# A change to a kernel

A Trainium2 kernel in raw Bass. Each change is traced through the code before it is run; then its result is given, and at the end why.

## The inputs

From the reference program:

~~~python
D_MODEL = 1024
BATCH = 1
SEQ = 1024
DEPTH = 1
CHUNK = 64
POOL_WINDOWS = (2, 4, 8, 16)
POOL_GROUP = 64
D_POOL = POOL_GROUP * len(POOL_WINDOWS)
N_HEADS = 8
HEAD_DIM = 64
D_ATTN = N_HEADS * HEAD_DIM
N_PREV_CHUNKS = 8
BAND = (N_PREV_CHUNKS + 1) * CHUNK
REL_CLIP = 128
N_REL = 2 * REL_CLIP + 1
D_CONV = 256
CONV_WIDTH = 31
D_FF = 4 * D_MODEL
N_BRANCH = 3
IN_SIZES = (D_POOL, D_ATTN, D_ATTN, D_ATTN, 2 * D_CONV, N_BRANCH * D_MODEL)
IN_SPLITS = tuple(int(v) for v in np.cumsum(IN_SIZES)[:-1])
D_IN = int(sum(IN_SIZES))
ALPHA = (2.0 * DEPTH) ** 0.25
BETA = (8.0 * DEPTH) ** -0.25
LN_EPS = 1e-5
NEG_INF = -1e30
kernel_name = "hybrid_chunk_causal_pool_attn_conv_block"
_drawn_inputs = setup_inputs
def setup_inputs(seed: int = 0) -> dict:
    key = jax.random.key(seed)
    ks = jax.random.split(key, 26)
    L, D = DEPTH, D_MODEL
    def nrm(k, shape, scale):
        return jax.random.normal(k, shape, jnp.float32) * scale
    return {
        'x': nrm(ks[0], (BATCH, SEQ, D), 1.0),
        'c': nrm(ks[1], (BATCH, D), 1.0),
        'w_ada': nrm(ks[2], (L, D, 6 * D), 0.5 * D ** -0.5),
        'b_ada': nrm(ks[3], (L, 6 * D), 0.02),
        'w_in': nrm(ks[4], (L, D, D_IN), D ** -0.5),
        'b_gate': nrm(ks[5], (L, N_BRANCH * D), 0.1),
        'w_pool': nrm(ks[6], (L, len(POOL_WINDOWS), POOL_GROUP, POOL_GROUP), POOL_GROUP ** -0.5),
        'pool_scale': 1.0 + nrm(ks[7], (L, D_POOL), 0.1),
        'rel_bias': nrm(ks[8], (L, N_HEADS, N_REL), 0.1),
        'conv_w': nrm(ks[9], (L, CONV_WIDTH, D_CONV), CONV_WIDTH ** -0.5),
        'conv_b': nrm(ks[10], (L, D_CONV), 0.02),
        'conv_ln_g': 1.0 + nrm(ks[11], (L, D_CONV), 0.05),
        'conv_ln_b': nrm(ks[12], (L, D_CONV), 0.02),
        'w_br_pool': nrm(ks[13], (L, D_POOL, D), BETA * D_POOL ** -0.5),
        'w_br_attn': nrm(ks[14], (L, D_ATTN, D), BETA * D_ATTN ** -0.5),
        'w_br_conv': nrm(ks[15], (L, D_CONV, D), BETA * D_CONV ** -0.5),
        'w_o': nrm(ks[16], (L, D, D), BETA * D ** -0.5),
        'ln_mix_g': 1.0 + nrm(ks[17], (L, D), 0.05),
        'ln_mix_b': nrm(ks[18], (L, D), 0.02),
        'w_ff1': nrm(ks[19], (L, D, D_FF), D ** -0.5),
        'b_ff1': nrm(ks[20], (L, D_FF), 0.02),
        'w_ff2': nrm(ks[21], (L, D_FF, D), BETA * D_FF ** -0.5),
        'b_ff2': nrm(ks[22], (L, D), 0.02),
        'ln_ff_g': 1.0 + nrm(ks[23], (L, D), 0.05),
        'ln_ff_b': nrm(ks[24], (L, D), 0.02),
    }
def setup_inputs(seed=0):
    import zlib
    import numpy as np
    out = dict(_drawn_inputs(seed))
    spreads = {}
    factors = {'b_ada': 3.627,
     'b_gate': 8.0,
     'pool_scale': 8.0,
     'rel_bias': 31.624,
     'conv_b': 8.0,
     'conv_ln_g': 34.385,
     'conv_ln_b': 64.0,
     'w_br_attn': 3.407,
     'ln_mix_b': 2.924,
     'b_ff1': 8.0,
     'b_ff2': 8.0,
     'ln_ff_b': 2.849}
    for name, (base, spread) in spreads.items():
        noise = np.random.default_rng([zlib.crc32(name.encode()), seed]).standard_normal(out[name].shape)
        drawn = base * np.exp(spread * noise) if base else spread * noise
        out[name] = __import__('jax').numpy.asarray(drawn.astype(out[name].dtype))
    for name, factor in factors.items():
        out[name] = (out[name] * factor).astype(out[name].dtype)
    return out
~~~

## The kernel

This version passes the check below. Parts that the changes do not touch are left out, as marked.

~~~python
import concourse.bass as bass
from concourse import mybir
from contextlib import ExitStack
SEQ = 1024
D = 1024
P = 128
KT = D // P
ST = SEQ // P
HALF = 512
D_POOL, D_ATTN, D_CONV = 256, 512, 256
CHUNK, N_PREV = 64, 8
HEADS, HEAD_DIM = 8, 64
# ... lines 13 to 16 left out
D_FF = 4 * D
# ... lines 18 to 26 left out
C_GATE = C_CONV + 2 * D_CONV
R_ADA, R_GATE, R_FF1 = 0, 48, 72
R_CONVB, R_CLNG, R_CLNB, R_PSC = 104, 106, 108, 110
ROWS_A, ROWS_C = 112, 2 * TAPS
N_P1 = 6
N_GATE0 = N_P1 + 3 * PAIRS
N_FF0 = N_GATE0 + 4 * KT
PLAIN = 4
FF_BLOCKS = D_FF // P
FF_PAIRS = FF_BLOCKS // 2
FIRST_PAIR = PLAIN // 2
PRODUCTS = 7
RAWS = 4
SLOTS = 8
# ... lines 41 to 46 left out
def trunk_layer(nc, x, c, w_ada, b_ada, w_in, b_gate, w_pool, pool_scale, rel_bias, conv_w, conv_b,
# ... lines 48 to 51 left out
    KB = 1024
    base = (nc.sbuf_base + 63) // 64 * 64
    top = nc.sbuf_usable_end
    def at(name, shape, dt, offset):
        size = 4
        for n in shape[1:]:
            size *= n
        assert base + offset + size <= top, (name, base + offset + size - top)
        return nc.alloc_sbuf_tensor_at(name, shape, dt, offset=base + offset)
    act_hi = at("act_hi", [P, KT, SEQ], f32r, 0)
    act_lo = at("act_lo", [P, KT, SEQ], f32r, 32 * KB)
    mid = at("mid", [P, KT, SEQ], f32, 64 * KB)
    w_raw = [at(f"w_raw{i}", [P, KT, P], f32, (96 + 4 * i) * KB) for i in range(2)]
    w_hi = [at(f"w_hi{i}", [P, KT, P], f32r, (104 + 4 * i) * KB) for i in range(2)]
    w_lo = [at(f"w_lo{i}", [P, KT, P], f32r, (112 + 4 * i) * KB) for i in range(2)]
    X = 120 * KB
# ... lines 68 to 85 left out
    h_pad = at("h_pad", [P, 2, PAD + SEQ], f32, X + 83 * KB + 512)
    z_pool = mid[:, 0:2, :]
    w_pool_bd = at("w_pool_bd", [P, 2, P], f32, X + 92 * KB)
    sq = at("sq", [P, 2, SEQ], f32, X + 64 * KB)
    conv_sig = [at(f"conv_sig{i}", [P, SEQ], f32, X + (72 + 4 * i) * KB) for i in range(2)]
    conv_std = conv_sig[1]
    br_hi = at("br_hi", [P, KT, SEQ], f32r, X)
    br_lo = at("br_lo", [P, KT, SEQ], f32r, X + 32 * KB)
# ... lines 94 to 99 stand in the diff
    tmp = [at(f"tmp{i}", [P, D], f32, X + (84 + 4 * i) * KB) for i in range(2)]
    mix_tmp = [at(f"mix_tmp{i}", [P, D], f32, (96 + 4 * i) * KB) for i in range(2)]
    gate_mix = at("gate_mix", [P, D], f32, X + 92 * KB)
# ... lines 103 to 109 stand in the diff
    set_hi = [at(f"set_hi{i}", [P, PRODUCTS, KT // 2, P], f32r, (64 + 28 * i) * KB) for i in range(2)]
    set_lo = [at(f"set_lo{i}", [P, PRODUCTS, KT // 2, P], f32r, (78 + 28 * i) * KB) for i in range(2)]
    pair_raw = [at(f"pair_raw{i}", [P, KT, 2 * P], f32, X + (80 - 8 * i) * KB) for i in range(2)]
    s_raw = at("s_raw", [P, 4, KT // 2, P], f32, X + 64 * KB)
    p1_copy, u2, u3, u4 = (at(n, [P, HALF], f32, X + (48 + 2 * i) * KB)
                           for i, n in enumerate(("p1_copy", "u2", "u3", "u4")))
    h_buf = [at(f"h_buf{i}", [P, 2, SEQ], f32, X + (88 - 32 * i) * KB) for i in range(2)]
# ... lines 117 to 138 left out
    cols = little("cols", [P, ROWS_A + ROWS_C])
# ... lines 140 to 148 left out
    bn = little("bn", [P, 12])
    mean_var = little("mean_var", [P, ST, 2])
    rstd = little("rstd", [P, ST])
# ... lines 152 to 157 stand in the diff
    out_rows = out[0].rearrange("(t p) d -> t p d", p=P)
    ada_view = w_ada[0].rearrange("(p k) n -> p k n", k=8)
    win_view = w_in[0].rearrange("(k p) n -> p k n", p=P)
    resid_rows = resid_dram.rearrange("(t p) d -> t p d", p=P)
    wff1_view = w_ff1[0].rearrange("(k p) n -> p k n", p=P)
# ... lines 163 to 165 left out
    def win_col(n):
# ... lines 167 to 170 left out
        pair, part = divmod(n - N_P1, 3)
# ... lines 172 to 174 left out
    with ExitStack() as ctx:
        ps = ctx.enter_context(nc.psum_tensor("ps", [P, 8, HALF], f32))
        def sem(name):
            return ctx.enter_context(nc.semaphore(name))
        def banks(b, n=2):
            return ps[:, b:b + n, :].rearrange("p b n -> p (b n)")
        def f(ap):
            return ap.bitcast(f32)
# ... lines 183 to 185 left out
        w_arrived = [sem(f"w_arrived{i}") for i in range(2)]
        pool_w_in, rel_in, rel_stored = sem("pool_w_in"), sem("rel_in"), sem("rel_stored")
        bias_in = [sem(f"bias_in{i}") for i in range(2)]
        row_in = [sem(f"row_in{i}") for i in range(2)]
# ... lines 190 to 198 left out
        w_hi_done, w_lo_done = sem("w_hi_done"), sem("w_lo_done")
        row_hi_done, row_lo_done = sem("row_hi_done"), sem("row_lo_done")
# ... lines 201 to 220 left out
        centred1, x2_end_done = sem("centred1"), sem("x2_end_done")
        mg_hi_done, mg_lo_done = sem("mg_hi_done"), sem("mg_lo_done")
        mix_done, mix_free, res_done, x1_done = sem("mix_done"), sem("mix_free"), sem("res_done"), sem("x1_done")
        x2t_done, x2_tmp_done, x2_hi_done, x2_lo_done = (
            sem("x2t_done"), sem("x2_tmp_done"), sem("x2_hi_done"), sem("x2_lo_done"))
        ff2b_scaled, x1_scaled, mix_scaled, y_scaled = (
            sem("ff2b_scaled"), sem("x1_scaled"), sem("mix_scaled"), sem("y_scaled"))
# ... lines 228 to 235 stand in the diff
        pair_relu, pair_sq = sem("pair_relu"), sem("pair_sq")
        k_in = [sem(f"k_in{i}") for i in range(RAWS)]
# ... lines 238 to 244 left out
        def block_used(n):
            if n < N_P1:
                return z_done, 8 + n + 1
            pair, part = divmod(n - N_P1, 3)
            return h_done, 6 * pair + 2 * part + 2
        W0_GATES = 16 * N_GATE0 // 2
        LAST = KT - 1
        N_LAST = N_GATE0 + 4 * LAST
        W0_LAST = [W0_GATES + 32 * LAST, W0_GATES + 64 * LAST]
# ... lines 254 to 259 stand in the diff
            return 3 * (p - FIRST_PAIR + 1)
        def prods_before(p):
            return PRODUCTS * (p - FIRST_PAIR)
        def posts_before(p):
            return PRODUCTS * (p - FIRST_PAIR)
        def h_before(p):
            return 2 * (p - FIRST_PAIR)
# ... lines 267 to 289 left out
        def _(sp):
            def load_block(n):
                if n >= 2:
                    sp.wait_ge(w_lo_done, n - 1)
                c0 = win_col(n)
                sp.dma_start(w_raw[n % 2][:, :, :], win_view[:, :, c0:c0 + P]).then_inc(w_arrived[n % 2], 16)
# ... lines 296 to 356 left out
            def load_branches(slot, col):
                for k0, k1, view in ((0, 2, brp_view), (2, 6, bra_view), (6, 8, brc_view)):
                    sp.dma_start(w_raw[slot][:, k0:k1, :], view[:, :, bass.ds(col, P)]).then_inc(w_arrived[slot], 16)
            sp.wait_ge(w_lo_done, N_GATE0 + 2)
            load_branches((N_GATE0 + 3) % 2, 0)
            with sp.Fori(2, KT) as j_next:
                j = j_next - 1
                first = [sp.snap(j * P + (C_GATE + b * D)) for b in range(3)]
                cut = [sp.snap(j * 4 + (N_GATE0 + b - 1)) for b in range(4)]
                for b in range(4):
                    sp.wait_ge(w_lo_done, cut[b])
                    slot = (N_GATE0 + b) % 2
                    if b < 3:
                        sp.dma_start(w_raw[slot][:, :, :], win_view[:, :, bass.ds(first[b], P)])\
                            .then_inc(w_arrived[slot], 16)
# ... lines 372 to 377 left out
            def load_row(q, src):
                sp.dma_start(row_raw[q % 2][:, :], src).then_inc(row_in[q % 2], 16)
# ... lines 380 to 382 left out
            sp.wait_ge(w_lo_done, N_LAST - 1)
            load_branches(0, LAST * P)
            for b in range(3):
                c0 = C_GATE + b * D + LAST * P
                sp.wait_ge(w_lo_done, N_LAST + b)
                sp.dma_start(w_raw[(b + 1) % 2][:, :, :], win_view[:, :, c0:c0 + P]).then_inc(w_arrived[(b + 1) % 2], 16)
            for q in range(2, KT):
                if q in (4, 7):
                    n = 0 if q == 4 else 1
                    sp.wait_ge(w_lo_done, N_FF0 + n - 1)
# ... lines 393 to 398 stand in the diff
            for i in range(ST):
                sp.wait_ge(mg_lo_done, i + 1)
# ... lines 401 to 403 left out
            def load_pair(p):
                if p < FIRST_PAIR + 2:
                    if p == FIRST_PAIR:
# ... lines 407 to 413 stand in the diff
                    .then_inc(pair_in[p % 2], 16)
            def store_plain(n):
                sp.wait_ge(sq_done, n + 1)
                sp.dma_start(h_dram[n * P:(n + 1) * P, :], h_buf[0][:, n % 2, :]).then_inc(plain_stored[n % 2], 16)
            def store_pair(p):
                for i in range(2):
                    sp.wait_ge(pair_sq, h_before(p) + 1 + i)
                    sp.dma_start(h_dram[(2 * p + i) * P:(2 * p + i + 1) * P, :], h_buf[p % 2][:, i, :])\
                        .then_inc(h_stored[p % 2], 16)
            def load_k(q):
# ... lines 424 to 440 stand in the diff
            load_pair(FIRST_PAIR + 1)
            store_plain(2)
            store_plain(3)
            for p in range(FIRST_PAIR, FF_PAIRS):
                if p + 2 < FF_PAIRS:
                    load_pair(p + 2)
                if p == FF_PAIRS - 1:
                    sp.wait_ge(set_lo_done, sets_ready(p))
                    for n in range(2):
                        sp.wait_ge(plain_stored[n], 16 * PLAIN // 2)
# ... lines 451 to 463 stand in the diff
                sp.dma_start(out_rows[t], y_tmp[t % 2][:, :]).then_inc(stored[t % 2], 16)
            for q in range(FF_BLOCKS + SLOTS, 2 * FF_BLOCKS):
                load_k(q)
# ... lines 467 to 469 left out
            for h in range(2):
                cs = slice(h * HALF, (h + 1) * HALF)
# ... lines 472 to 483 left out
        def ff_arrived(n):
            return W0_FF[n % 2] + 16 * (n // 2 + 1)
# ... lines 486 to 488 left out
        def _(pool):
# ... lines 490 to 514 left out
            def window_mean(c, half, total):
                rows = slice(64 * half, 64 * half + 64)
                first = total[rows, 0:16]
# ... lines 518 to 560 left out
            pool.wait_ge(ln_in, 32)
            for t in range(ST + 1):
                if t < ST - 1:
# ... lines 564 to 576 stand in the diff
                    nc.gpsimd.tensor_tensor(row, row, ff2_bias[:, :], ALU.add).then_inc(res_done, 1)
                    pool.wait_ge(res_done, t)
            for t in range(ST - 1):
                pool.wait_ge(y_scaled, t + 1)
                tile = y_tmp[t % 2][:, :]
                nc.gpsimd.tensor_tensor(tile, tile, ln_b2[:, :], ALU.add).then_inc(y_ready, 1)
# ... lines 583 to 598 left out
        def _(act):
            def copy(out, in_, **kw):
                return nc.scalar.activation(out, in_, ACT.Copy, **kw)
            def cut_hi(n):
                act.wait_ge(w_arrived[n % 2], arrived(n))
                if n >= 2:
                    act.wait_ge(*block_used(n - 2))
                copy(w_hi[n % 2][:, :, :], w_raw[n % 2][:, :, :]).then_inc(w_hi_done, 1)
# ... lines 607 to 642 left out
            def take_half(pair, r):
                hz = 6 * pair + r
                part, half = divmod(r, 2)
# ... lines 646 to 683 left out
            for a in range(N_STEPS + 2):
                pair, i = divmod(a, STEPS)
                if a < N_STEPS:
                    col, cs = a % (2 * STEPS), prob_cols(i)
                    act.wait_ge(biased, a + 1)
                    nc.scalar.activation(probs[a % 2][:, cs], probs[a % 2][:, cs], ACT.Exp,
                                         bias=neg_max[:, col:col + 1], scale=-1.0,
# ... lines 691 to 712 left out
                if pool_mix_unit(a) is not None:
                    t, half = divmod(pool_mix_unit(a), 2)
# ... lines 715 to 732 left out
            for t in range(2):
                act.wait_ge(cnormed, 2 if t == 1 else 1)
                nc.scalar.activation(conv_sig[t][:, :], mid[:, 6 + t, :], ACT.Sigmoid,
                                     bias=cols[:, R_CLNB + t:R_CLNB + t + 1],
# ... lines 737 to 740 left out
            def gate_sigmoid(j, b, src):
                nc.scalar.activation(gate[b][:, :], src, ACT.Sigmoid,
                                     bias=cols[:, bass.ds(j + (R_GATE + 8 * b), 1)]).then_inc(sig_done, 1)
# ... lines 744 to 754 left out
            def gate_half_step(j, b):
                act.wait_ge(g_done, j * 3 + (b + 1 - EARLY))
                if b == 0:
                    act.wait_ge(w_lo_done, j * 4 + (N_GATE0 + 2))
                gate_sigmoid(j, b, banks(2 * (b % 2)))
            def cut_hi_into(slot, count):
                act.wait_ge(w_arrived[slot], count)
                copy(w_hi[slot][:, :, :], w_raw[slot][:, :, :]).then_inc(w_hi_done, 1)
# ... lines 763 to 776 left out
            def cut_row_hi(k):
                act.wait_ge(row_in[k % 2], 16 * (k // 2 + 1))
                copy(br_hi[:, k, :], row_raw[k % 2][:, :]).then_inc(row_hi_done, 1)
            def cut_merged_hi(k):
                act.wait_ge(merged_step, 3 * (k + 1))
                copy(act_hi[:, k, :], mid[:, k, :]).then_inc(mg_hi_done, 1)
            act.wait_ge(y_done, 3 * KT)
            act.wait_ge(merged_step, 3 * LAST)
            copy(tmp[1][:, :], banks(2)).then_inc(y2_saved, 1)
# ... lines 786 to 793 left out
            cut_hi_into(0, ff_arrived(0))
# ... lines 795 to 798 left out
            gate_sigmoid(LAST, 2, banks(0))
            for k in range(1, KT):
                cut_merged_hi(k)
            cut_hi_into(1, ff_arrived(1))
# ... lines 803 to 808 stand in the diff
            def modulate(q, k_end):
                act.wait_ge(x2t_done, q + 1)
                for k in range(k_end):
                    ins = nc.scalar.activation(tmp[q % 2][:, k * P:(k + 1) * P],
                                               banks(4 + 2 * (q % 2))[:, k * P:(k + 1) * P], ACT.Identity,
                                               bias=mod[:, 24 + k:25 + k], scale=mod[:, 32 + k:33 + k])
                ins.then_inc(x2_tmp_done, 1)
            def cut_x2_hi(q):
                act.wait_ge(x2_tmp_done, q + 1)
# ... lines 818 to 823 stand in the diff
                norm(first_norm(t), t, mix_tmp[t % 2][:, :])
                if t >= 1:
# ... lines 826 to 841 left out
            act.wait_ge(x2_end_done, 1)
            cut_x2_hi(ST - 1)
            scale_residual(ST - 1)
            def finish_plain(n):
                act.wait_ge(f1_done, n + 1)
                if n == 0:
                    act.wait_ge(x2_lo_done, ST)
                    act.wait_ge(mix_free, ST)
# ... lines 850 to 856 stand in the diff
            def cut_t_hi(i, out, raw):
                act.wait_ge(t_added, i)
                copy(out, raw[:, :, :]).then_inc(t_hi_done, 1)
            def cut_set_hi(p):
                s = p % 2
                act.wait_ge(pair_in[s], 16 * ((p - FIRST_PAIR) // 2 + 1))
                if p == FIRST_PAIR:
                    act.wait_ge(spilled, 16 * ST)
                elif p == FIRST_PAIR + 1:
                    act.wait_ge(f1_done, PLAIN)
                    act.wait_ge(w_lo_done, N_FF0 + PLAIN)
                else:
                    act.wait_ge(prod_done, prods_before(p - 1))
                copy(set_hi[s][:, 0:2, :, :].rearrange("p i k n -> p (i k) n"), pair_raw[s][:, :, 0:P])\
                    .then_inc(set_hi_done, 1)
                copy(set_hi[s][:, 2, :, :], pair_raw[s][:, KT // 2:, P:2 * P]).then_inc(set_hi_done, 1)
            def cut_sums_hi(p):
                act.wait_ge(s_added, 4 * (p - FIRST_PAIR + 1))
                copy(set_hi[p % 2][:, 3:7, :, :], s_raw[:, :, :, :]).then_inc(set_hi_done, 1)
# ... lines 876 to 882 stand in the diff
            def finish_h(p, i):
                row, n = h_buf[p % 2][:, i, :], 2 * p + i
                act.wait_ge(post_done, posts_before(p) + 6 + i)
                nc.scalar.activation(row, row, ACT.Relu,
                                     bias=cols[:, R_FF1 + n:R_FF1 + n + 1]).then_inc(pair_relu, 1)
                act.wait_ge(pair_relu, h_before(p) + i + 1)
                nc.scalar.activation(row, row, ACT.Square).then_inc(pair_sq, 1)
            def cut_k_hi(q):
                s, rs = q % SLOTS, q % RAWS
                act.wait_ge(k_in[rs], 32 * (q // RAWS + 1))
                if q < SLOTS:
                    act.wait_ge(prod_done, prods_before(FF_PAIRS - 1 if q < 2 else FF_PAIRS))
                else:
                    act.wait_ge(k_used, q - SLOTS + 1)
# ... lines 897 to 914 stand in the diff
                save_first(p)
                if p + 1 < FF_PAIRS:
                    cut_sums_hi(p + 1)
# ... lines 918 to 921 left out
                if p + 1 == FF_PAIRS:
# ... lines 923 to 940 left out
        def _(dve):
# ... lines 942 to 946 left out
            def cut_lo(n):
                dve.wait_ge(w_hi_done, n + 1)
                nc.vector.tensor_tensor(w_lo[n % 2][:, :, :], w_raw[n % 2][:, :, :], f(w_hi[n % 2][:, :, :]),
                                        ALU.subtract).then_inc(w_lo_done, 1)
# ... lines 951 to 985 left out
            def gate_chunk(i):
                dve.wait_ge(reduced, i + 1)
                dve.wait_ge(ada_bias_in, 32)
                half = slice(i % 2 * HALF, i % 2 * HALF + HALF)
# ... lines 990 to 1025 left out
            def take_half_lo(pair, r):
                part, half = divmod(r, 2)
# ... lines 1028 to 1069 left out
            for a in range(N_STEPS + 1):
                pair, i = divmod(a, STEPS)
                if a < N_STEPS:
# ... lines 1073 to 1078 left out
                    bias = bias_rev[pair % 2][:, 0:width_of(i)][:, ::-1]
# ... lines 1080 to 1164 left out
            def cut_row_lo(k):
                dve.wait_ge(row_hi_done, k + 1)
                nc.vector.tensor_tensor(br_lo[:, k, :], row_raw[k % 2][:, :], f(br_hi[:, k, :]), ALU.subtract)\
                    .then_inc(row_lo_done, 1)
# ... lines 1169 to 1184 left out
            nc.vector.tensor_tensor(tmp[1][:, :], tmp[1][:, :], gate[2][:, :], ALU.mult).then_inc(y_used, 1)
# ... lines 1186 to 1189 left out
            def cut_x2(t):
                dve.wait_ge(x2_hi_done, t + 1)
                nc.vector.tensor_tensor(act_lo[:, :, t * P:(t + 1) * P],
                                        tmp[t % 2][:, :].rearrange("p (k s) -> p k s", s=P),
                                        f(act_hi[:, :, t * P:(t + 1) * P]), ALU.subtract).then_inc(x2_lo_done, 1)
# ... lines 1195 to 1197 left out
            def take_mix(t):
                dve.wait_ge(mix_done, t + 1)
                if t >= 2:
                    dve.wait_ge(x1_done, t - 1)
                nc.vector.tensor_tensor(mix_tmp[t % 2][:, :], banks(2 * (t % 2)), gate_mix[:, :], ALU.mult)\
                    .then_inc(mix_free, 1)
            def add_residual(t):
                row = mid[:, t, :]
                dve.wait_ge(mix_free, t + 1)
                dve.wait_ge(x_in[t], 32)
                link(nc.vector.scalar_tensor_tensor(out=row, in0=row, scalar=ALPHA, in1=mix_tmp[t % 2][:, :],
                                                    op0=ALU.mult, op1=ALU.add))
                stats(row, t)
            def second_stats(t):
                dve.wait_ge(x1_done, t + 1)
                stats(mid[:, t, :], t)
            for t in range(ST - 1):
                scratch = mix_tmp[t % 2][:, :]
                take_mix(t)
# ... lines 1217 to 1222 stand in the diff
                if t >= 1:
                    scale_bias(second_norm(t - 1), t - 1)
                dve.wait_ge(normed, first_norm(t) + 1)
                nc.vector.tensor_tensor(scratch, scratch, ln_g[:, :], ALU.mult).then_inc(mix_scaled, 1)
            t = ST - 1
            row = mid[:, t, :]
# ... lines 1229 to 1234 left out
            nc.vector.scalar_tensor_tensor(out=row, in0=row, scalar=mean_var[:, t, 0:1], in1=ln_g[:, :],
                                           op0=ALU.subtract, op1=ALU.mult).then_inc(centred1, 1)
# ... lines 1237 to 1239 left out
            nc.vector.scalar_tensor_tensor(out=row, in0=row, scalar=rstd[:, t:t + 1], in1=ln_b[:, :],
                                           op0=ALU.mult, op1=ALU.add).then_inc(x1_done, 1)
# ... lines 1242 to 1249 left out
            for k in range(KT // 2, KT):
                ins = nc.vector.tensor_scalar(tmp[t % 2][:, k * P:(k + 1) * P],
                                              banks(4 + 2 * (t % 2))[:, k * P:(k + 1) * P],
                                              mod[:, 32 + k:33 + k], mod[:, 24 + k:25 + k], ALU.mult, ALU.add)
# ... lines 1254 to 1279 stand in the diff
            def add_sums(p):
                s, n, lo, hi = p % 2, 4 * (p - FIRST_PAIR), slice(0, KT // 2), slice(KT // 2, KT)
                raw = pair_raw[s]
# ... lines 1283 to 1289 stand in the diff
                nc.vector.tensor_tensor(s_raw[:, 2], a11, a21, ALU.subtract).then_inc(s_added, 1)
                dve.wait_ge(s_added, n + 1)
                nc.vector.tensor_tensor(s_raw[:, 1], s_raw[:, 0], a11, ALU.subtract).then_inc(s_added, 1)
                dve.wait_ge(s_added, n + 3)
                nc.vector.tensor_tensor(s_raw[:, 3], a12, s_raw[:, 1], ALU.subtract).then_inc(s_added, 1)
            def cut_set_lo(p):
                s, n = p % 2, sets_ready(p - 1)
                dve.wait_ge(set_hi_done, n + 1)
                nc.vector.tensor_tensor(set_lo[s][:, 0:2, :, :].rearrange("p i k n -> p (i k) n"),
                                        pair_raw[s][:, :, 0:P],
                                        f(set_hi[s][:, 0:2, :, :]).rearrange("p i k n -> p (i k) n"),
                                        ALU.subtract).then_inc(set_lo_done, 1)
                dve.wait_ge(set_hi_done, n + 2)
                nc.vector.tensor_tensor(set_lo[s][:, 2, :, :], pair_raw[s][:, KT // 2:, P:2 * P],
                                        f(set_hi[s][:, 2, :, :]), ALU.subtract).then_inc(set_lo_done, 1)
            def cut_sums_lo(p):
                s = p % 2
                dve.wait_ge(set_hi_done, sets_ready(p))
                dve.wait_ge(s_added, 4 * (p - FIRST_PAIR + 1))
                nc.vector.tensor_tensor(set_lo[s][:, 3:7, :, :], s_raw[:, :, :, :], f(set_hi[s][:, 3:7, :, :]),
                                        ALU.subtract).then_inc(set_lo_done, 1)
            def post(p, i):
# ... lines 1312 to 1316 left out
                if i == 0:
                    dve.wait_ge(p1_saved, p - FIRST_PAIR + 1)
                elif i == 3:
                    if p < FIRST_PAIR + 2:
                        for m in range(2):
                            dve.wait_ge(plain_stored[m], 16 * PLAIN // 2)
                    else:
                        dve.wait_ge(h_stored[p % 2], 32 * ((p - FIRST_PAIR) // 2))
                dve.wait_ge(post_done, n + i)
                nc.vector.tensor_tensor(out, ps[:, prod_bank(p, prod), :], other[:, :], ALU.add).then_inc(post_done, 1)
            def scale_k(q):
                rs = q % RAWS
                dve.wait_ge(k_in[rs], 32 * (q // RAWS + 1))
                nc.vector.tensor_tensor(w2_raw[rs][:, :], w2_raw[rs][:, :], gate_ff[:, :], ALU.mult)\
                    .then_inc(w2_scaled, 1)
            def cut_k_lo(q):
                s, rs = q % SLOTS, q % RAWS
                dve.wait_ge(k_hi_done, 2 * q + 1)
                nc.vector.tensor_tensor(h_lo[s][:, :], h_raw[rs][:, :], f(h_hi[s][:, :]), ALU.subtract)
                dve.wait_ge(k_hi_done, 2 * q + 2)
# ... lines 1337 to 1349 stand in the diff
                else:
                    scale_k(0)
                    scale_k(1)
                post(p, 0)
                if p + 1 < FF_PAIRS:
                    cut_set_lo(p + 1)
                post(p, 1)
                if p + 1 < FF_PAIRS:
# ... lines 1358 to 1367 left out
            def take_tile(t):
                if t == 3:
                    dve.wait_ge(k_used, FF_BLOCKS)
# ... lines 1371 to 1381 left out
            def last_tile():
                t = ST - 1
                row, tile = resid[:, t, :], y_tmp[t % 2]
# ... lines 1385 to 1430 left out
        def _(pe):
            def product(out, parts, first, last):
                (sh, sl), (mh, ml) = parts
                nc.tensor.matmul(out, sh, mh, start=first, stop=False)
                nc.tensor.matmul(out, sh, ml, start=False, stop=False)
                return nc.tensor.matmul(out, sl, mh, start=False, stop=last)
            def act_part(k, cs):
                return act_hi[:, k, cs], act_lo[:, k, cs]
            def w_part(n, k):
                return w_hi[n % 2][:, k, :], w_lo[n % 2][:, k, :]
            def half_cols(h):
                return slice(h * HALF, (h + 1) * HALF)
# ... lines 1443 to 1450 left out
            def reduce_chunk(i):
# ... lines 1452 to 1459 left out
                else:
                    bank, first = (6, 0) if i < 4 else (7, 6)
# ... lines 1462 to 1509 left out
            def project(pair, m):
                part, r = divmod(m, 48)
                half, kk = divmod(r, 24)
# ... lines 1513 to 1542 left out
            def scores(a):
                pair, i = divmod(a, STEPS)
                s, width = pair % 2, width_of(i)
# ... lines 1546 to 1558 left out
                for part in range(parts):
                    ks = slice(first_key + part * n, first_key + (part + 1) * n)
# ... lines 1561 to 1673 left out
            pe.wait_ge(w_lo_done, N_LAST + 1)
# ... lines 1675 to 1682 left out
            for b in range(3):
                pe.wait_ge(w_lo_done, N_LAST + b + 2)
# ... lines 1685 to 1693 left out
            def transpose_x2(t):
                pe.wait_ge(normed, second_norm(t) + 1)
                if t >= 2:
                    pe.wait_ge(x2_tmp_done, t - 1)
                for k in range(KT):
                    ins = nc.tensor.transpose(banks(4 + 2 * (t % 2))[:, k * P:(k + 1) * P],
                                              tmp[t % 2][:, k * P:(k + 1) * P], ident[:, :])
                ins.then_inc(x2t_done, 1)
            for tiles in ((1, 0),) + tuple((t,) for t in range(2, ST)):
                if tiles[0] >= 2:
                    pe.wait_ge(mix_free, tiles[0] - 1)
                if tiles[0] == 2:
                    pe.wait_ge(y_used, 3 * KT)
                for k in range(KT):
                    if tiles[0] == 1:
                        pe.wait_ge(mg_lo_done, k + 1)
                        pe.wait_ge(row_lo_done, k + 1)
                    for t in sorted(tiles) if k == KT - 1 else tiles:
                        if k == 0 and t < 2:
                            pe.wait_ge(sig_done, 3 * KT - t)
                        for h in range(2):
                            cs = half_cols(h)
                            ins = product(ps[:, 2 * (t % 2) + h, :],
                                          (act_part(k, slice(t * P, (t + 1) * P)), (br_hi[:, k, cs], br_lo[:, k, cs])),
                                          k == 0, k == KT - 1)
                        if k == KT - 1:
# ... lines 1720 to 1760 stand in the diff
                before += FIRST_PAIR
                if old == 0:
                    pe.wait_ge(p1_saved, before - FIRST_PAIR + 1)
                else:
                    pe.wait_ge(post_done, posts_before(before) + (1, 4, 3, 5, 6, 7)[old - 1])
            def winograd(p):
                s = p % 2
                pe.wait_ge(set_lo_done, sets_ready(p))
                for i, (stat, hi, lo) in enumerate((
                        (0, act_hi[:, lower, early], act_lo[:, lower, early]), (4, t_hi[1], t_lo[1]),
# ... lines 1771 to 1778 stand in the diff
                                                                  (hi[:, k, :], lo[:, k, :])), k == 0, k == KT // 2 - 1)
                    ins.then_inc(prod_done, 1)
            for p in range(FIRST_PAIR, FF_PAIRS):
                winograd(p)
            def ff2(q, t, h):
                k, s, tok, cs = q % FF_BLOCKS, q % SLOTS, slice(t % 4 * P, (t % 4 + 1) * P), half_cols(h)
                return product(ps[:, tile_bank(t) + h, :],
                               ((h_hi[s][:, tok], h_lo[s][:, tok]), (w2_hi[s][:, cs], w2_lo[s][:, cs])),
                               k == 0, k == FF_BLOCKS - 1)
            GATHER = 4
            def free_tile(t):
                if t < 4:
                    pe.wait_ge(p1_saved, FF_PAIRS - FIRST_PAIR)
                    pe.wait_ge(post_done, posts_before(FF_PAIRS - 1) + (0, 4, 5, 7)[t])
                else:
                    pe.wait_ge(acc_done, t - 3)
            for part in range(2):
# ... lines 1796 to 1813 left out
                pe.wait_ge(k_lo_done, q0 + FF_BLOCKS)
# ... lines 1815 to 1850 left out
~~~

## The check

Each version is built for the chip and then run in the instruction-level simulator with its race detector on. The run must end, and the outputs must be finite and agree with the reference within bounds. A version can fail by a data race, a semaphore race, a deadlock, NaN or inf, wrong values, a read of memory that it has not written, or a refusal by the build. The simulator fills memory that was never written with NaN and refuses most reads of bytes that still belong to an earlier tile.

## Change 1, to the kernel above

~~~diff
--- before.py
+++ after.py
@@ -94,6 +94,9 @@
     gate_z = [at(f"gate_z{i}", [P, SEQ], f32, X + (92 + 4 * i) * KB) for i in range(2)]
     gate = [at(f"gate{i}", [P, SEQ], f32, X + (72 + 4 * i) * KB) for i in range(3)]
     row_raw = [at(f"row_raw{i}", [P, D], f32, X + (64 + 4 * i) * KB) for i in range(2)]
+    plain_raw = row_raw[0]
+    plain_hi = at("plain_hi", [P, KT, P], f32r, X + 68 * KB)
+    plain_lo = at("plain_lo", [P, KT, P], f32r, X + 64 * KB)
     ln_g = at("ln_g", [P, D], f32, X + 72 * KB)
     ln_b = at("ln_b", [P, D], f32, X + 76 * KB)
     ff2_bias = at("ff2_bias", [P, D], f32, X + 80 * KB)
@@ -103,7 +106,7 @@
     gate_ff = at("gate_ff", [P, D], f32, X + 96 * KB)
     t1_raw = at("t1_raw", [P, KT // 2, HALF], f32, X + 48 * KB)
     t4_raw = at("t4_raw", [P, KT // 2, HALF], f32, X + 56 * KB)
-    t3_raw = at("t3_raw", [P, KT // 2, HALF], f32, X + 64 * KB)
+    t3_raw = at("t3_raw", [P, KT // 2, HALF], f32, X + 32 * KB)
     t2_raw = at("t2_raw", [P, KT // 2, HALF], f32, X + 72 * KB)
     t_hi = [None] + [at(f"t{i + 2}_hi", [P, KT // 2, HALF], f32r, X + 16 * i * KB) for i in range(3)]
     t_lo = [None] + [at(f"t{i + 2}_lo", [P, KT // 2, HALF], f32r, X + (16 * i + 8) * KB) for i in range(3)]
@@ -152,6 +155,7 @@
     neg_mean = little("neg_mean", [P, ST])
     rel_dram = nc.dram_tensor("rel_scratch", (HEADS, 768), f32, kind="Internal").ap()
     h_dram = nc.dram_tensor("h_scratch", (D_FF, SEQ), f32, kind="Internal").ap()
+    u2_dram = nc.dram_tensor("u2_scratch", (P, KT, SEQ), f32, kind="Internal").ap()
     resid_dram = nc.dram_tensor("resid_scratch", (SEQ, D), f32, kind="Internal").ap()
     gate_dram = nc.dram_tensor("gate_scratch", (2, D), f32, kind="Internal").ap()
     x_rows = x[0].rearrange("(t p) d -> t p d", p=P)
@@ -228,8 +232,8 @@
         f1_done, relu_done, sq_done = sem("f1_done"), sem("relu_done"), sem("sq_done")
         spilled, plain_stored, h_stored = sem("spilled"), [sem(f"plain_stored{i}") for i in range(2)], \
             [sem(f"h_stored{i}") for i in range(2)]
-        u_joined, t_added, t_hi_done, t_lo_done = (
-            sem("u_joined"), sem("t_added"), sem("t_hi_done"), sem("t_lo_done"))
+        u_stored, u_in, t_added, t_hi_done, t_lo_done = (
+            [sem(f"u_stored{i}") for i in range(2)], sem("u_in"), sem("t_added"), sem("t_hi_done"), sem("t_lo_done"))
         pair_in = [sem(f"pair_in{i}") for i in range(2)]
         s_added, set_hi_done, set_lo_done = sem("s_added"), sem("set_hi_done"), sem("set_lo_done")
         prod_done, p1_saved, post_done = sem("prod_done"), sem("p1_saved"), sem("post_done")
@@ -254,6 +258,8 @@
         W0_FF = [W0_LAST[0] + 64, W0_LAST[1] + 32]
         def tile_bank(t):
             return (6, 0, 2, 4)[t % 4]
+        def plain_banks(n):
+            return (ps[:, 0:5:4, :], ps[:, 2:6:3, :], ps[:, 1:4:2, :], ps[:, 6:8, :])[n]
         def prod_bank(p, i):
             return (prods_before(p) + i + 4) % 8
         def sets_ready(p):
@@ -393,6 +399,8 @@
                     sp.dma_start(w_raw[n][:, :, :], wff1_view[:, :, n * P:(n + 1) * P]).then_inc(w_arrived[n], 16)
                 sp.wait_ge(row_lo_done, q - 1)
                 load_row(q, w_o[0, q * P:(q + 1) * P, :])
+            sp.wait_ge(row_lo_done, KT)
+            sp.dma_start(plain_raw[:, :], wff1_view[:, :, 2 * P:3 * P]).then_inc(row_in[0], 16)
             sp.wait_ge(y_used, 3 * KT)
             sp.dma_start(ln_g[:, :], ln_mix_g[0:1, :].partition_broadcast(P)).then_inc(ln_in, 16)
             sp.dma_start(ln_b[:, :], ln_mix_b[0:1, :].partition_broadcast(P)).then_inc(ln_in, 16)
@@ -407,7 +415,8 @@
                         sp.wait_ge(res_done, ST)
                         sp.wait_ge(x2_lo_done, ST - 1)
                     else:
-                        sp.wait_ge(t_lo_done, 2)
+                        sp.wait_ge(t_added, 4)
+                        sp.wait_ge(t_lo_done, 1)
                 else:
                     sp.wait_ge(set_lo_done, sets_ready(p - 2))
                 sp.dma_start(pair_raw[p % 2][:, :, :], wff1_view[:, :, 2 * p * P:2 * (p + 1) * P])\
@@ -424,17 +433,38 @@
                 k, cs = q % FF_BLOCKS, slice(q // FF_BLOCKS * HALF, (q // FF_BLOCKS + 1) * HALF)
                 if q >= RAWS:
                     sp.wait_ge(k_lo_done, q - RAWS + 1)
-                if q == PLAIN:
-                    for i in range(2):
-                        sp.wait_ge(h_stored[i], 32 * (FF_PAIRS - FIRST_PAIR) // 2)
+                if PLAIN <= q < FF_BLOCKS:
+                    sp.wait_ge(h_stored[k // 2 % 2], 32 * ((k // 2 - FIRST_PAIR) // 2 + 1))
                 sp.dma_start(w2_raw[q % RAWS][:, :], w_ff2[0, k * P:(k + 1) * P, :]).then_inc(k_in[q % RAWS], 16)
                 sp.dma_start(h_raw[q % RAWS][:, :], h_dram[k * P:(k + 1) * P, cs]).then_inc(k_in[q % RAWS], 16)
-            for t in range(ST):
+            def spill(t):
                 sp.wait_ge(res_done, t + 1)
                 sp.dma_start(resid_rows[t], mid[:, t, :]).then_inc(spilled, 16)
-            for n in range(2, PLAIN):
-                sp.wait_ge(w_lo_done, N_FF0 + n - 1)
-                sp.dma_start(w_raw[n % 2][:, :, :], wff1_view[:, :, n * P:(n + 1) * P]).then_inc(w_arrived[n % 2], 16)
+            def load_u(out, half, cs):
+                ks = slice(half * KT // 2, (half + 1) * KT // 2)
+                sp.dma_start(out[:, :, :], u2_dram[:, ks, cs]).then_inc(u_in, 16)
+            for q in range(ST):
+                sp.wait_ge(x2_tmp_done, q + 1)
+                if q == ST - 1:
+                    sp.wait_ge(x2_end_done, 1)
+                sp.dma_start(u2_dram[:, :, q * P:(q + 1) * P], tmp[q % 2][:, :].rearrange("p (k s) -> p k s", s=P))\
+                    .then_inc(u_stored[q % 2], 16)
+                if q >= 1:
+                    spill(q - 1)
+                if q == 5:
+                    sp.wait_ge(mix_done, ST)
+                    for i in range(2):
+                        sp.wait_ge(u_stored[i], 16 * ST // 4)
+                    load_u(t1_raw, 0, slice(0, HALF))
+                    load_u(t4_raw, 1, slice(0, HALF))
+                elif q == 6:
+                    sp.wait_ge(x1_done, ST)
+                    sp.dma_start(w_raw[1][:, :, :], wff1_view[:, :, 3 * P:4 * P]).then_inc(w_arrived[1], 16)
+            for i in range(2):
+                sp.wait_ge(u_stored[i], 16 * ST // 2)
+            load_u(t3_raw, 0, slice(HALF, SEQ))
+            load_u(t2_raw, 1, slice(HALF, SEQ))
+            spill(ST - 1)
             load_pair(FIRST_PAIR)
             store_plain(0)
             store_plain(1)
@@ -451,13 +481,15 @@
                     for q in range(RAWS):
                         load_k(q)
                 store_pair(p)
+            for q in range(RAWS, 2 * SLOTS):
+                load_k(q)
             sp.wait_ge(prod_done, prods_before(FF_PAIRS))
             sp.wait_ge(spilled, 16 * ST)
             for t in range(ST):
                 sp.dma_start(resid[:, t, :], resid_rows[t]).then_inc(resid_in, 16)
             sp.dma_start(ln_g2[:, :], ln_ff_g[0:1, :].partition_broadcast(P)).then_inc(ln_in, 16)
             sp.dma_start(ln_b2[:, :], ln_ff_b[0:1, :].partition_broadcast(P)).then_inc(ln_in, 16)
-            for q in range(RAWS, FF_BLOCKS + SLOTS):
+            for q in range(2 * SLOTS, FF_BLOCKS + SLOTS):
                 load_k(q)
             for t in range(ST // 2):
                 sp.wait_ge(y_ready, t + 1)
@@ -564,13 +596,6 @@
                     pool.wait_ge(mix_scaled, t + 1)
                     nc.gpsimd.tensor_tensor(mid[:, t, :], mix_tmp[t % 2][:, :], ln_b[:, :], ALU.add).then_inc(x1_done, 1)
                     pool.wait_ge(x1_done, t + 1)
-                if t == ST:
-                    pool.wait_ge(mix_done, ST)
-                    pool.wait_ge(x2_lo_done, ST // 2)
-                    for i, u in enumerate((t1_raw, t4_raw)):
-                        ks = slice(i * KT // 2, (i + 1) * KT // 2)
-                        nc.gpsimd.tensor_tensor(u[:, :, :], f(act_hi[:, ks, 0:HALF]), f(act_lo[:, ks, 0:HALF]), ALU.add)\
-                            .then_inc(u_joined, 1)
                 if t >= 1:
                     pool.wait_ge(x1_scaled, t)
                     row = mid[:, t - 1, :]
@@ -803,6 +828,7 @@
             def second_ln(q):
                 if q >= 2:
                     act.wait_ge(x2_lo_done, q - 1)
+                    act.wait_ge(u_stored[q % 2], 16 * (q // 2))
                 norm(second_norm(q), q, tmp[q % 2][:, :])
             def scale_residual(q):
                 copy(mid[:, q, :], mid[:, q, :], scale=ALPHA).then_inc(x1_scaled, 1)
@@ -818,6 +844,10 @@
                 copy(act_hi[:, :, q * P:(q + 1) * P], tmp[q % 2][:, :].rearrange("p (k s) -> p k s", s=P))\
                     .then_inc(x2_hi_done, 1)
             for t in range(ST - 1):
+                if t == 1:
+                    act.wait_ge(row_in[0], 16 * (KT // 2 + 1))
+                    act.wait_ge(row_lo_done, KT)
+                    copy(plain_hi[:, :, :], plain_raw[:, :].rearrange("p (k n) -> p k n", n=P)).then_inc(w_hi_done, 1)
                 take_root(first_norm(t), t)
                 if t >= 1:
                     take_root(second_norm(t - 1), t - 1)
@@ -850,7 +880,7 @@
                 if n >= 2:
                     act.wait_ge(plain_stored[n % 2], 16 * (n // 2))
                 row = h_buf[0][:, n % 2, :]
-                nc.scalar.activation(row, banks(2 * (n % 2)), ACT.Relu,
+                nc.scalar.activation(row.rearrange("p (h s) -> p h s", h=2), plain_banks(n), ACT.Relu,
                                      bias=cols[:, R_FF1 + n:R_FF1 + n + 1]).then_inc(relu_done, 1)
                 act.wait_ge(relu_done, n + 1)
                 nc.scalar.activation(row, row, ACT.Square).then_inc(sq_done, 1)
@@ -876,7 +906,7 @@
             def save_first(p):
                 act.wait_ge(prod_done, prods_before(p) + 1)
                 if p == FIRST_PAIR:
-                    act.wait_ge(t_lo_done, 4)
+                    act.wait_ge(t_lo_done, 2)
                 else:
                     act.wait_ge(post_done, posts_before(p - 1) + 5)
                 copy(p1_copy[:, :], ps[:, prod_bank(p, 0), :]).then_inc(p1_saved, 1)
@@ -897,18 +927,20 @@
                 copy(h_hi[s][:, :], h_raw[rs][:, :]).then_inc(k_hi_done, 1)
                 act.wait_ge(w2_scaled, q + 1)
                 copy(w2_hi[s][:, :], w2_raw[rs][:, :]).then_inc(k_hi_done, 1)
-            for n in range(2):
-                finish_plain(n)
-                cut_hi_into(n, ff_arrived(n + 2))
-            cut_t_hi(2, t_hi[2][:, :, :], t3_raw)
+            act.wait_ge(f1_done, 2)
+            cut_hi_into(1, ff_arrived(3))
+            finish_plain(0)
+            finish_plain(1)
+            cut_set_hi(FIRST_PAIR)
             cut_t_hi(3, t_hi[1][:, :, :], t2_raw)
-            cut_set_hi(FIRST_PAIR)
+            cut_sums_hi(FIRST_PAIR)
             finish_plain(2)
-            cut_sums_hi(FIRST_PAIR)
-            cut_t_hi(4, t_hi[3][:, :, :], t4_raw)
             act.wait_ge(f1_done, PLAIN)
             cut_t_hi(1, act_hi[:, 0:KT // 2, HALF:], t1_raw)
+            cut_t_hi(2, t_hi[2][:, :, :], t3_raw)
             finish_plain(3)
+            act.wait_ge(t_lo_done, 3)
+            cut_t_hi(4, t_hi[3][:, :, :], t4_raw)
             for p in range(FIRST_PAIR, FF_PAIRS):
                 if p + 1 < FF_PAIRS:
                     cut_set_hi(p + 1)
@@ -1217,6 +1249,10 @@
                 add_residual(t)
                 if t >= 1:
                     second_stats(t - 1)
+                if t == 2:
+                    dve.wait_ge(w_hi_done, N_FF0 + 3)
+                    nc.vector.tensor_tensor(plain_lo[:, :, :], plain_raw[:, :].rearrange("p (k n) -> p k n", n=P),
+                                            f(plain_hi[:, :, :]), ALU.subtract).then_inc(w_lo_done, 1)
                 if t >= 3:
                     cut_x2(t - 3)
                 scale_bias(first_norm(t), t)
@@ -1254,26 +1290,17 @@
             ins.then_inc(x2_end_done, 1)
             dve.wait_ge(x2_end_done, 1)
             cut_x2(t)
-            def cut_plain_lo(n):
-                dve.wait_ge(w_hi_done, N_FF0 + n + 1)
-                nc.vector.tensor_tensor(w_lo[n % 2][:, :, :], w_raw[n % 2][:, :, :], f(w_hi[n % 2][:, :, :]),
-                                        ALU.subtract).then_inc(w_lo_done, 1)
-            late = slice(HALF, SEQ)
-            for i, u in enumerate((t3_raw, t2_raw)):
-                ks = slice(i * KT // 2, (i + 1) * KT // 2)
-                if i == 0:
-                    dve.wait_ge(x2_lo_done, ST)
-                else:
-                    dve.wait_ge(x1_done, ST)
-                nc.vector.tensor_tensor(u[:, :, :], f(act_hi[:, ks, late]), f(act_lo[:, ks, late]), ALU.add)\
-                    .then_inc(u_joined, 1)
-            dve.wait_ge(u_joined, 4)
-            for i, (out, a, b) in enumerate(((t1_raw, t3_raw, t1_raw), (t3_raw, t2_raw, t3_raw),
-                                             (t2_raw, t2_raw, t1_raw), (t4_raw, t4_raw, t2_raw))):
+            dve.wait_ge(w_hi_done, N_FF0 + PLAIN)
+            nc.vector.tensor_tensor(w_lo[1][:, :, :], w_raw[1][:, :, :], f(w_hi[1][:, :, :]), ALU.subtract)\
+                .then_inc(w_lo_done, 1)
+            def add_t(i):
+                out, a, b = ((t1_raw, t3_raw, t1_raw), (t3_raw, t2_raw, t3_raw), (t2_raw, t2_raw, t1_raw),
+                             (t4_raw, t4_raw, t2_raw))[i]
+                dve.wait_ge(t_added, i)
                 nc.vector.tensor_tensor(out[:, :, :], a[:, :, :], b[:, :, :], ALU.subtract).then_inc(t_added, 1)
-                dve.wait_ge(t_added, i + 1)
-                if i in (1, 2):
-                    cut_plain_lo(i + 1)
+            dve.wait_ge(u_in, 64)
+            for i in range(3):
+                add_t(i)
             def cut_t_lo(i, out, raw, hi):
                 dve.wait_ge(t_hi_done, i)
                 nc.vector.tensor_tensor(out, raw[:, :, :], f(hi), ALU.subtract).then_inc(t_lo_done, 1)
@@ -1283,7 +1310,7 @@
                 a11, a12, a21, a22 = raw[:, lo, 0:P], raw[:, hi, 0:P], raw[:, lo, P:2 * P], raw[:, hi, P:2 * P]
                 dve.wait_ge(pair_in[s], 16 * ((p - FIRST_PAIR) // 2 + 1))
                 if p == FIRST_PAIR:
-                    dve.wait_ge(t_lo_done, 1)
+                    dve.wait_ge(f1_done, PLAIN - 1)
                 else:
                     dve.wait_ge(set_lo_done, sets_ready(p - 1))
                 nc.vector.tensor_tensor(s_raw[:, 0], a21, a22, ALU.add).then_inc(s_added, 1)
@@ -1337,13 +1364,14 @@
                 dve.wait_ge(w2_scaled, q + 1)
                 nc.vector.tensor_tensor(w2_lo[s][:, :], w2_raw[rs][:, :], f(w2_hi[s][:, :]), ALU.subtract)\
                     .then_inc(k_lo_done, 1)
-            cut_t_lo(1, t_lo[2][:, :, :], t3_raw, t_hi[2][:, :, :])
-            cut_t_lo(2, t_lo[1][:, :, :], t2_raw, t_hi[1][:, :, :])
             add_sums(FIRST_PAIR)
             cut_set_lo(FIRST_PAIR)
             cut_sums_lo(FIRST_PAIR)
-            cut_t_lo(3, t_lo[3][:, :, :], t4_raw, t_hi[3][:, :, :])
-            cut_t_lo(4, act_lo[:, 0:KT // 2, HALF:], t1_raw, act_hi[:, 0:KT // 2, HALF:])
+            cut_t_lo(1, t_lo[1][:, :, :], t2_raw, t_hi[1][:, :, :])
+            cut_t_lo(2, act_lo[:, 0:KT // 2, HALF:], t1_raw, act_hi[:, 0:KT // 2, HALF:])
+            cut_t_lo(3, t_lo[2][:, :, :], t3_raw, t_hi[2][:, :, :])
+            add_t(3)
+            cut_t_lo(4, t_lo[3][:, :, :], t4_raw, t_hi[3][:, :, :])
             for p in range(FIRST_PAIR, FF_PAIRS):
                 if p + 1 < FF_PAIRS:
                     add_sums(p + 1)
@@ -1720,41 +1748,38 @@
                             ins.then_inc(mix_done, 1)
                 if tiles[0] >= 2:
                     transpose_x2(tiles[0] - 2)
-            def ff1_half(t, h):
+            def plain_cols(n, h, first, width):
                 for k in range(KT):
-                    ins = product(ps[:, 2 * (t % 2) + h, :], (w_part(t, k), act_part(k, half_cols(h))),
+                    part = (plain_hi[:, k, :], plain_lo[:, k, :]) if n == 2 else w_part(n, k)
+                    ins = product(plain_banks(n)[:, h, first:first + width],
+                                  (part, act_part(k, slice(h * HALF + first, h * HALF + first + width))),
                                   k == 0, k == KT - 1)
                 return ins
-            def ff1_quarter(t, q):
-                cs = slice(q * HALF // 2, (q + 1) * HALF // 2)
-                for k in range(KT):
-                    ins = product(banks(2 * (t % 2))[:, cs], (w_part(t, k), act_part(k, cs)), k == 0, k == KT - 1)
-                return ins
             pe.wait_ge(x2_lo_done, ST // 2)
-            for t in range(2):
-                pe.wait_ge(w_lo_done, N_FF0 + t + 1)
-                pe.wait_ge(mix_free, ST - 1 + t)
-                ff1_half(t, 0)
-                transpose_x2(ST - 2 + t)
+            for n in range(3):
+                pe.wait_ge(w_lo_done, N_FF0 + n + 1)
+                pe.wait_ge(mix_free, ST - 1 + n % 2)
+                plain_cols(n, 0, 0, HALF)
+                if n != 1:
+                    transpose_x2(ST - 2 + n // 2)
             for q in (2, 3):
                 pe.wait_ge(x2_lo_done, 2 * (q + 1))
-                for t in range(2):
-                    ins = ff1_quarter(t, q)
+                for n in range(2):
+                    ins = plain_cols(n, 1, (q - 2) * HALF // 2, HALF // 2)
                     if q == 3:
                         ins.then_inc(f1_done, 1)
-            for t in range(2, PLAIN):
-                pe.wait_ge(w_lo_done, N_FF0 + t + 1)
-                pe.wait_ge(relu_done, t - 1)
-                ff1_half(t, 0)
-                ff1_half(t, 1).then_inc(f1_done, 1)
+            plain_cols(2, 1, 0, HALF).then_inc(f1_done, 1)
+            pe.wait_ge(w_lo_done, N_FF0 + PLAIN)
+            for h in range(2):
+                ins = plain_cols(3, h, 0, HALF)
+            ins.then_inc(f1_done, 1)
             lower, upper = slice(0, KT // 2), slice(KT // 2, KT)
             early, late = slice(0, HALF), slice(HALF, SEQ)
             def bank_read(p, i):
                 if prods_before(p) + i < 8:
-                    if i == 0 and p == FIRST_PAIR:
-                        pe.wait_ge(x2_tmp_done, ST)
-                        pe.wait_ge(x2_end_done, 1)
-                    elif i == 4:
+                    if i < 2 and p == FIRST_PAIR:
+                        pe.wait_ge(relu_done, i + 1)
+                    elif i == 2:
                         pe.wait_ge(relu_done, PLAIN)
                     return
                 before, old = divmod(prods_before(p) + i - 8, PRODUCTS)
@@ -1771,8 +1796,8 @@
                         (3, act_hi[:, lower, late], act_lo[:, lower, late]), (5, t_hi[2], t_lo[2]),
                         (1, act_hi[:, upper, early], act_lo[:, upper, early]),
                         (6, act_hi[:, upper, late], act_lo[:, upper, late]), (2, t_hi[3], t_lo[3]))):
-                    if p == FIRST_PAIR and i in (1, 2):
-                        pe.wait_ge(t_lo_done, 2 * i)
+                    if p == FIRST_PAIR and i in (1, 2, 3, 6):
+                        pe.wait_ge(t_lo_done, min(i, 4))
                     bank_read(p, i)
                     for k in range(KT // 2):
                         ins = product(ps[:, prod_bank(p, i), :], ((set_hi[s][:, stat, k, :], set_lo[s][:, stat, k, :]),
~~~

### Trace

1. Hunks in order.
 - New `plain_raw = row_raw[0]`, `plain_hi` at X+68 KB, `plain_lo` at X+64 KB. `t3_raw` moves from X+64 to X+32 KB.
 - DRAM `u2_scratch`; semaphore `u_joined` becomes `u_stored[2]` and `u_in`; `plain_banks`.
 - SP: loads block 2 into `plain_raw` on `row_in[0]`; `load_pair(3)` gate changes; `load_k` waits on `h_stored` per block; the spill loop also stores `tmp[q % 2]` to DRAM and reloads it by `load_u`; w_ff2 blocks 4 to 15 move ahead of the residual reload.
 - Pool: two joins removed.
 - ACT: `second_ln` waits on `u_stored`; cuts `plain_hi` at t == 1; `finish_plain` reads `plain_banks`; `save_first` gate and final order change.
 - DVE: cuts `plain_lo` at t == 2; joins removed; `add_t`; `add_sums` gate and order change.
 - PE: `plain_cols`, new bank waits, new `t_lo_done` waits.

2. Plain block 2. `row_in[0]` gets 64 from rows 0, 2, 4 and 6, then 16 more. ACT waits `16 * (KT // 2 + 1)` = 80, so the count fits. `plain_hi` covers `row_raw[1]` (X+68..72), and ACT's `row_lo_done, KT` wait covers row 7. `plain_lo` shares all bytes of `plain_raw`: the subtract has an identical output and first-input pattern, not a shifted overlap, so each element is read before its own write. `w_hi_done` rises to N_FF0+3 here and N_FF0+4 with `cut_hi_into(1, ff_arrived(3))`; `w_lo_done` follows. `s_raw` (X+64..72) overwrites both later, after `dve.wait_ge(f1_done, PLAIN - 1)` = 3, which the end of block 2 posts.

3. DRAM round trip. Does `u_stored` mix DMAs in flight? `second_ln(4)` waits `u_stored[0]` >= 32 before tile 4 exists, and SP stores tile 4 only at `x2_tmp_done` 5, so tiles 0 and 2 have landed before the third store. The 32-wait at q == 5 is thus exact, and 64 at the end needs all four on each parity. `u_in` is waited only at its full 64. The four quadrants match the removed joins: t1 lower early, t4 upper early, t3 lower late, t2 upper late.

4. Destinations. t1, t3 and t4 lie over `br_lo`; SP has waited `mix_done, ST`. `t2_raw` (X+72..80) lies over `ln_g` and `ln_b`; SP has waited `x1_done, ST` at q == 6, whose posts follow the last reads. `w_raw[1]` lies over `mix_tmp[1]`, freed by that same wait.

5. T order. `add_t` 0, 1, 2, then lo cuts 1 (t2), 2 (t1), 3 (t3), `add_t(3)`, lo cut 4. `t3_raw` X+32..40 is also `t_hi[3]`; ACT's `act.wait_ge(t_lo_done, 3)` precedes the t4 cut. `pair_raw[1]` is `t2_raw`; `load_pair(3)` waits `t_added` 4 and `t_lo_done` 1, covering the add and both cuts. Products 1, 2, 3 and 6 wait 1, 2, 3 and 4, which match t2, the rewritten lower-late act, t3 and t4. No cycle: ACT's `t_hi_done` 3 needs `f1_done` 4 and DVE work already past; DVE's `add_sums` needs `f1_done` 3 only.

6. PSUM. Blocks use banks (0,4), (2,5), (1,3), (6,7). Mix tiles 6 and 7 hold 0,1 and 2,3; `mix_free` 7, 8, 7 covers first halves 0, 2, 1, and the earlier wait for 8 already covers bank 3. Block 3 on 6,7 follows `x2_lo_done` 8, which follows `x2_tmp_done` 8 and `x2_end_done`. Product banks 4, 5, 6 wait relu 1, 2, 4. That holds.

7. Banks 4 and 5 before that: does `x2_lo_done` 6 at q = 2 cover ACT's modulate read of tile 6 there? It covers tiles 0 to 5. `transpose_x2(7)` waits `normed` for tile 7; that implies `modulate(6)` only if ACT issues it before `second_ln(7)`. Those ACT lines (826 to 841) are left out, so this remains open.

8. Buffer life of `tmp`. The new DMA reads of `tmp` last until `u_stored` rises. Who next writes each `tmp`?
 - Tiles 0 to 5: the next `second_ln`, gated on `u_stored[q % 2]`, if every later tile uses it; tile 7's call is unprinted.
 - Tile 6, `tmp[0]` X+84..88: `pair_raw[0]` X+80..88, written by `load_pair(FIRST_PAIR)`, after SP's `u_stored` wait for 64. Closed.
 - Tile 7, `tmp[1]` X+88..92: `h_buf[0]` starts at X+88 and is [P, 2, 1024] fp32, so `h_buf[0][:, 0, :]` is exactly X+88..92. Its writer is ACT in `finish_plain(0)`.

9. What orders ACT's write after the tile-7 store? The store is issued at `x2_tmp_done` 8 and `x2_end_done` 1. `finish_plain(0)` waits `f1_done` 1, `x2_lo_done, ST` and `mix_free, ST`; the body is printed whole. `x2_lo_done` 8 covers DVE's read of `tmp[1]`, not the DMA's. Ahead of it ACT waits `f1_done` 2 and `w_arrived[1]` for block 3, a load SP issued at q == 6, before the tile-7 store. `f1_done` 2 comes from PE after `x2_lo_done`, `w_lo_done` N_FF0+3 at most and `mix_free`: none passes through `u_stored`. `spilled` 128 does follow SP's wait for 64, but ACT meets it in `cut_set_hi(FIRST_PAIR)`, after `finish_plain(0)` and `finish_plain(1)`. DVE's `u_in` wait comes later too and feeds nothing ACT awaits there. An unprinted unchanged line cannot name the new semaphore `u_stored`. The Trainium skill's DMA page says only the full completion count shows a DMA has finished; here, queue order on SP gives nothing to ACT. So a DMA read and an ACT write of X+88..92 are unordered. In time, several microseconds of matmuls usually separate them, so the values would probably be right.

10. Remaining: `load_k`. q = 4 waits `h_stored[0]` 32, q = 6 `h_stored[1]` 32, q = 31 `h_stored[1]` 224. DVE's `post` waits for earlier same-parity stores before the next pair's rows exist, so counts do not mix. Blocks 4 to 15 need `k_used` up to 4 at most and no residual tile in the printed lines. No cycle seen.

11. Weighing: the arithmetic, counts and slots hold. The tile-7 store of `tmp[1]` against `finish_plain(0)` writing `h_buf[0][:, 0, :]` has no ordering chain on any schedule, and a detector that goes by ordering should report it. Banks 4 and 5 would be the same class if the unseen order is adverse. The forecast is a data race; the way to a pass is a detector that needs actual overlap in time.

Verdict before the run: it fails with a data race (chance of passing: 27 in 100).

### Result

The version failed with a data race.

~~~text
RaceCondition: Single-core race (core 0)
WRITE(h_buf0_133) without proper synchronization with prior op READ(tmp1_107) that updates u_stored1 to 64, but this WRITE only waited on u_stored1 >= 48. The prior op is SDMA packets on HWDGE queue of SP (qSPDynamicHW) engines 0,1,2,3,4,5,6,7,8,9,10,11,12,13,14,15 (#154 on engine 0).
Prior Instruction I-444 :  SP DMACopy wait:S[x2_end_done]>=1 out=[dt.float32@u2_scratch_set+896:[[1024, 1024], [1, 1], [1, 128]]] in=[dt.float32@tmp1_107_set:[[1024, 128], [128, 8], [1, 128]]] queue=qSPDynamicHW mode=Copy oob_is_err=True cce_op=AluOpType.bypass single_packet=False ant_dge_precooked=False  update:S[u_stored1]+=16
Current Instruction I-2022 : ACT Activation wait:S[mix_free]>=8 out=[dt.float32@h_buf0_133_set:[[2048, 128], [1, 1024]]] in=[dt.float32@ps_set:[[4096, 128], [2048, 2], [1, 512]], dt.float32@cols_181_set+72:[[174, 128], [1, 1]], 1, 0] func=ActivationFunctionType.Relu  update:S[relu_done]++1
~~~

## Trying a fix

Steps 8 and 9 name this fault: `tmp1` is `tmp[1]`, read by the tile-7 store, and `h_buf0` is written by `finish_plain(0)`. ACT knows `u_stored1` only to 48. A repair must make ACT wait for 64 before that write; other printed overwrites already wait.

~~~diff
--- before.py
+++ after.py
@@ -876,4 +876,5 @@
                 act.wait_ge(f1_done, n + 1)
                 if n == 0:
+                    act.wait_ge(u_stored[1], 16 * ST // 2)
                     act.wait_ge(x2_lo_done, ST)
                     act.wait_ge(mix_free, ST)
~~~

All four odd-tile stores raise `u_stored[1]` by 16 each, so 64 means that the tile-7 read has ended before the Relu writes. SP issues that store without needing any later ACT work, so no cycle arises. The remaining risk is a second fault behind this one, in the new T order or the early `load_k` calls, parts of which are left out. The PE writes to banks 4 and 5 come earlier and raised no report. Chance of passing: 82 in 100.

The patched version passed the check.

The pass confirms that the added wait closes the reported pair and that it adds no deadlock; the patched version was not run on a chip. The patch cures the fault: ACT now writes `h_buf[0]` only after the DMA's read of `tmp[1]` has ended. It gives up only the freedom to start `finish_plain(0)` while that store is still in flight; every hunk of the change stays. The try's "A repair must make ACT wait for 64" is too narrow: a wait by ACT for `spilled` 128 before `finish_plain(0)` would order the write too, because SP issues the last spill after its own wait for 64.

## Why change 1 failed

Before the change no printed DMA read `tmp[1]` there: its last reader was DVE's `cut_x2`, and `act.wait_ge(x2_lo_done, ST)` covered it. The change gave those bytes a new reader, the DMA, which that wait does not count.

The deciding rule is in the Trainium skill's DMA page: only the full completion count shows that a DMA has finished. On a chip, h data could reach `u2_dram` for tile 7 and corrupt `t2_raw` and `t3_raw`, from which `add_t` forms all four; harm is possible, not run.

The trace in hindsight. Steps 8 and 9 decided it. Step 9 is false in "none passes through `u_stored`": `x2_lo_done` 8 follows tile 7's normalisation, and the wait on `u_stored[1]` that ACT makes for it, likely in `second_ln(7)`, reaches 48; what is missing is 64. Step 8's "tile 7's call is unprinted" was a fair doubt, and the message's 48 fits that call. Step 7 rested on left-out ACT lines about banks 4 and 5. The patched version keeps those banks and PE waits and passed, so the checker found no conflict there; for a chip this stays open. Step 9's "several microseconds" is a guess.

To carry over. When a buffer gains a DMA reader, take each later writer of those bytes, under every aliased name, and require that the write is ordered after the DMA's read, the last transfer included, for example by a wait for the full count that the writer makes itself or that another engine makes ahead of what the writer waits for; a wait that covered the old compute reader need not cover it.
